# A change to a kernel

A Trainium2 kernel in raw Bass. Each change is traced through the code before it is run; then its result is given, and at the end why.

## The inputs

From the reference program:

~~~python
D_MODEL = 1024
BATCH = 1
SEQ = 256
DEPTH = 2
MEM_LEN = 256
POOL_WIDTH = D_MODEL // 2
POOL_GROUPS = 4
POOL_WINDOWS = (2, 4, 8, 16)
POOL_GROUP_IN = POOL_WIDTH // POOL_GROUPS
POOL_GROUP_OUT = D_MODEL // POOL_GROUPS
CONV_WIDTH = D_MODEL // 2
CONV_KERNEL = 31
IN_COLS = POOL_WIDTH + 2 * CONV_WIDTH + 2 * D_MODEL
N_XHEADS = 4
XHEAD_DIM = D_MODEL // N_XHEADS
D_FF = 2816
N_EXPERTS = 8
TOP_K = 2
N_DENSE = (DEPTH + 1) // 2
N_MOE = DEPTH // 2
EPS = 1e-6
kernel_name = "hybrid_pool_conformer_xattn_moe_trunk"
_drawn_inputs = setup_inputs
def setup_inputs(seed: int = 0) -> dict:
    key = jax.random.key(seed)
    ks = iter(jax.random.split(key, 32))
    f32 = jnp.float32
    def w(shape, fan_in):
        return jax.random.normal(next(ks), shape, f32) * (fan_in ** -0.5)
    def gain(shape):
        return 1.0 + 0.01 * jax.random.normal(next(ks), shape, f32)
    def bias(shape):
        return 0.01 * jax.random.normal(next(ks), shape, f32)
    return {
        "x": jax.random.normal(next(ks), (BATCH, SEQ, D_MODEL), f32),
        "mem": jax.random.normal(next(ks), (BATCH, MEM_LEN, D_MODEL), f32),
        "g_mix": gain((DEPTH, D_MODEL)),
        "w_in": w((DEPTH, D_MODEL, IN_COLS), D_MODEL),
        "w_pool": w((DEPTH, POOL_GROUPS, POOL_GROUP_IN, POOL_GROUP_OUT), POOL_GROUP_IN),
        "pool_scale": 1.0 + 0.02 * jax.random.normal(next(ks), (DEPTH, D_MODEL), f32),
        "w_dw": w((DEPTH, CONV_KERNEL, 1, CONV_WIDTH), CONV_KERNEL),
        "b_dw": bias((DEPTH, CONV_WIDTH)),
        "conv_ln_g": gain((DEPTH, CONV_WIDTH)),
        "conv_ln_b": bias((DEPTH, CONV_WIDTH)),
        "w_conv_out": w((DEPTH, CONV_WIDTH, D_MODEL), CONV_WIDTH),
        "w_mix_out": w((DEPTH, D_MODEL, D_MODEL), D_MODEL),
        "g_xattn": gain((DEPTH, D_MODEL)),
        "g_mem": gain((DEPTH, D_MODEL)),
        "w_xq": w((DEPTH, D_MODEL, D_MODEL), D_MODEL),
        "w_xkv": w((DEPTH, D_MODEL, 2 * D_MODEL), D_MODEL),
        "w_xo": w((DEPTH, D_MODEL, D_MODEL), D_MODEL),
        "g_ffn": gain((DEPTH, D_MODEL)),
        "w_ffn_gu": w((N_DENSE, D_MODEL, 2 * D_FF), D_MODEL),
        "w_ffn_down": w((N_DENSE, D_FF, D_MODEL), D_FF),
        "w_router": w((N_MOE, D_MODEL, N_EXPERTS), D_MODEL),
        "b_router": bias((N_MOE, N_EXPERTS)),
        "w_moe_gu": w((N_MOE, N_EXPERTS, D_MODEL, 2 * D_FF), D_MODEL),
        "w_moe_down": w((N_MOE, N_EXPERTS, D_FF, D_MODEL), D_FF),
        "g_final": gain((D_MODEL,)),
    }
def setup_inputs(seed=0):
    import zlib
    import numpy as np
    out = dict(_drawn_inputs(seed))
    spreads = {}
    factors = {'g_mix': 3.067,
     'conv_ln_g': 6.317,
     'conv_ln_b': 4.026,
     'g_xattn': 8.0,
     'g_mem': 8.0,
     'g_final': 185.002,
     'g_ffn': 8.0,
     'b_router': 64.0}
    for name, (base, spread) in spreads.items():
        noise = np.random.default_rng([zlib.crc32(name.encode()), seed]).standard_normal(out[name].shape)
        drawn = base * np.exp(spread * noise) if base else spread * noise
        out[name] = jnp.asarray(drawn.astype(out[name].dtype))
    for name, factor in factors.items():
        out[name] = (out[name] * factor).astype(out[name].dtype)
    return out
~~~

## The kernel

This version passes the check below. Parts that the changes do not touch are left out, as marked.

~~~python
from contextlib import ExitStack
import concourse.bass as bass
from concourse import mybir
F32 = mybir.dt.float32
F32R = mybir.dt.float32r
I32 = mybir.dt.int32
ALU = mybir.AluOpType
ACT = mybir.ActivationFunctionType
X_AXIS = mybir.AxisListType.X
P = 128
EPS = 1e-6
UNIT = 2048
RING_A = 4
RING_M = 11
# ... lines 15 to 19 left out
        self.before = {}
        self.last = [None] * 8
    def add(self, label, bank):
        self.used[bank] += 1
        assert label not in self.of, label
        self.of[label] = (bank, self.used[bank])
        self.before[label], self.last[bank] = self.last[bank], label
def stream_plan(depth, n_blocks):
    units = []
    for L in range(depth):
        units += [("a", L, 0), ("b", L, 0), ("a", L, 1), ("b", L, 1), ("pin", L, 0), ("pin", L, 1)]
        units += [("gate", L, j) for j in range(8)]
        units += [("wpool", L, 0)]
        units += [("k", L, j) for j in range(4)]
        units += [("v", L, j) for j in range(3)]
        units += [("cout", L, j) for j in range(2)]
        units += [("mix", L, j) for j in range(4)]
        units += [("q", L, j) for j in range(4)]
        units += [("v", L, 3)]
        units += [("xo", L, j) for j in range(4)]
        if L % 2 == 0:
            units += ffn_units(L, n_blocks)
    return units
def ffn_units(L, n_blocks):
    units = []
    for b in range(n_blocks):
        units += [("gu", L, 2 * b), ("gu", L, 2 * b + 1)]
# ... lines 47 to 52 stand in the diff
    DEPTH, D = g_mix.shape
    S = x.shape[1]
    KC = D // P
    NT = S // P
    CW = w_dw.shape[3]
    CC = CW // P
# ... lines 59 to 64 left out
    FF = w_ffn_down.shape[1]
    FB = 256
    NB = FF // FB
    NE = w_moe_gu.shape[1]
    VROWS = 4 * DEPTH * KC + DEPTH * KC + 3 * DEPTH * CC
    assert (D, S, CW, DEPTH, NE) == (1024, 256, 512, 2, 8) and NB * FB == FF and VROWS <= P
# ... lines 71 to 77 stand in the diff
    plan.add(("vec",), 0)
    def norm_id(kind, L):
        return {"mix": (0, 4), "mem": (1, 1), "xattn": (2, 5), "ffn": (3, 6), "final": (7, 7)}[kind][L]
    def plan_norm(kind, L, at=(4, 5, 6, 7), pieces=range(4)):
        for b in pieces:
            plan.add(("norm", norm_id(kind, L), b), at[b])
    V_BANK, COUT_BANK, MIX_BANK = (6, 0), 2, (6, 4)
    plan_norm("mix", 0)
    for (kind, L, j) in units:
        if kind in ("a", "b"):
# ... lines 88 to 100 left out
        elif kind in ("mix", "xo") and j % 2 == 0:
# ... lines 102 to 117 left out
        if (kind, j) in (("mix", 2), ("q", 0)):
# ... lines 119 to 121 left out
        if (kind, L, j) in (("xo", 1, 3), ("gu", 0, 0)):
# ... lines 123 to 131 left out
        if kind == "gu" and j % 2 == 1:
            plan.add(("hT", L, j // 2), 2)
            if j == 1:
                for t in range(NT):
                    for n in range(2):
                        plan.add(("ffn", L, n, t), 4 + 2 * n + t)
        if kind == "down" and j == NB - 1:
            plan_norm("mix", 1)
    plan.add(("logitsT",), 0)
# ... lines 141 to 155 stand in the diff
        if b == 1:
            per.add(("PT",), 7)
        if b:
            per.add(("hT", b - 1), 2)
        if b == 1:
# ... lines 161 to 167 stand in the diff
        def sb(name, shape, dt=F32):
            return ctx.enter_context(nc.sbuf_tensor(name, shape, dt))
        def sem(name):
            return ctx.enter_context(nc.semaphore(name))
        bank = [ctx.enter_context(nc.psum_tensor(f"bank{b}", [P, 512], F32)) for b in range(8)]
        bank_full = [sem(f"bank_full{b}") for b in range(8)]
        arena = sb("arena", [P, RING_M * UNIT])
        raw = [arena[:, s * UNIT:(s + 1) * UNIT] for s in range(RING_M)]
        at = RING_A * UNIT
        def carve(n):
            nonlocal at
            at += n
            assert at <= RING_M * UNIT
# ... lines 181 to 209 left out
        XH = sb("XH", [P, KC, S], F32R)
        XL = sb("XL", [P, KC, S], F32R)
        MH = sb("MH", [P, KC * S], F32R)
        ML = sb("ML", [P, KC * S], F32R)
# ... lines 214 to 216 left out
        xnl = ML[:, :].rearrange("p (t d) -> p t d", t=NT)
        SH = sb("SH", [P, CC, S], F32R)
        SL = sb("SL", [P, CC, S], F32R)
        yh = SH[:, :, :].rearrange("p (n a) s -> p n (a s)", n=2)
        yl = SL[:, :, :].rearrange("p (n a) s -> p n (a s)", n=2)
        sh = sb("sh", [P, 4, FB])
# ... lines 223 to 233 stand in the diff
        iota = sb("iota", [P, P])
        vec = sb("vec", [P, VROWS + DEPTH * TAPS * CC])
        icnt = sb("icnt", [P, CC, PPAD])
        m16 = sb("m16", [P, CC, PPAD])
        ss = sb("ss", [P, 8, NT, 2])
        mhalf = sb("mhalf", [P, NT])
        vv = sb("vv", [P, 8, NT])
        rs = sb("rs", [P, 8, NT])
        wr = sb("wr", [P, KC, NE])
        wrh = sb("wrh", [P, KC, NE], F32R)
# ... lines 244 to 250 stand in the diff
        LOG, F1, L2, F2, SEL, COM, TMP, PRI, SC = (lg[:, i] for i in range(9))
        m12 = sb("m12", [P, 8, NT])
        slotT = sb("slotT", [P, NT, 2 * NE + 1])
        combT = sb("combT", [P, NT, 2 * NE])
        cur = sb("cur", [P, 2, NT])
        tokid = sb("tokid", [P, NT])
        idx = sb("idx", [P, 1], I32)
        xrows = nc.dram_tensor("xrows", [S, D], F32).ap()
        xg = xn[:, 0, :]
# ... lines 260 to 262 left out
        GC = {"mix": 0, "xattn": DEPTH * KC, "mem": 2 * DEPTH * KC, "ffn": 3 * DEPTH * KC}
        PS0 = 4 * DEPTH * KC
        BD0 = PS0 + DEPTH * KC
# ... lines 266 to 274 left out
        raw_landed = [sem(f"raw_landed{s}") for s in range(RING_M)]
# ... lines 276 to 292 left out
        zc_ready, z_ready, z_hi, z_lo, x_add, kT_ready, v_ready, qT_ready = (sem(n) for n in (
# ... lines 294 to 296 left out
        silu_done, h_ready, hT_hi, hT_lo = (sem(n) for n in ("silu_done", "h_ready", "hT_hi", "hT_lo"))
# ... lines 298 to 300 left out
        tok_ready, xrows_out, idx_ready, xg_in, gather_go = (sem(n) for n in (
            "token_ids", "xrows_stored", "idx_ready", "rows_gathered", "gather_go"))
        nit_ready, cur_ready, PM_ready, PMr_ready, PT_ready, g_hi, g_lo, y_hi, y_lo, out_ready, stored = (
            sem(n) for n in ("nit_ready", "cur_ready", "PM_ready", "PMr_ready", "PT_ready", "gather_hi",
# ... lines 305 to 310 left out
        def mfull(label, it):
            b, k = per.of[label]
            return bank_full[b], it * per.used[b] + (base[b] + k)
        def bk(label):
            return bank[(plan.of.get(label) or per.of.get(label))[0]]
        def last_result(kind, L, j):
# ... lines 317 to 326 left out
            if kind == "down" and j == NB - 1:
                return ("ffn", L, 1, NT - 1)
            return None
        n_used, used_at = 0, []
        for u in units:
# ... lines 332 to 347 stand in the diff
            return unit_used, it * used_per + (off * used_per + used_base + moe_used[i % NM])
        XN = {("mix", 0): 0, ("mem", 0): 1, ("mix", 1): 2, ("ffn", 1): 3}
        def xadd(L, stage, i):
            return 12 * L + {"mix": 0, "xo": 4, "ffn": 8}[stage] + i + 1
        def read(label):
# ... lines 353 to 367 left out
            return {
# ... lines 369 to 380 left out
                "pT": lambda h: (pT_ready, 4 * L + h + 1),
                "pv": lambda h: (o_lo, 4 * L + h + 1),
                "gu": lambda b, t: (h_ready, 2 * b + t + 1),
                "hT": lambda b: (hT_lo, b + 1),
            }[kind](*r[1:])
# ... lines 386 to 393 stand in the diff
                "rowsT": lambda b: (g_lo, 2, 4 + b + 1),
                "scatter": lambda q: (x_add, 4, xadd(1, "ffn", q)),
            }[kind](*r)
            return s, it * n + (k - n * back)
        def wsrc(kind, L, j):
# ... lines 399 to 418 left out
        def wdst(kind, slot):
            r = raw[slot]
            if kind in ("a", "b", "pin", "gate", "k", "q"):
                return r.rearrange("p (k n) -> p k n", k=8)
            if kind == "wpool":
                return r[:, 0:1024].rearrange("p (g n) -> p g n", g=4)
            if kind == "gu":
                return r.rearrange("p (k s f) -> p k s f", k=4, s=2)
            if kind == "down":
                return r.rearrange("p (k n) -> p k n", k=2)
            return r.rearrange("p (k n) -> p k n", k=4)
        def gathered(b):
            return bank[GATHER_BANK[b]][:, :].rearrange("p (c s) -> p c s", c=2)[:, :, 0:P]
        def rows_T(b):
            return bank[ROWS_BANK[b]][:, :].rearrange("p (c s) -> p c s", c=4)
# ... lines 434 to 437 left out
        def _(sp):
            for t in range(NT):
                sp.dma_start(xs[:, t, :], x[0].rearrange("(t p) d -> p t d", p=P)[:, t]).then_inc(x_in[t], 16)
            sp.dma_start(wdst("a", 0), wsrc(*units[0])).then_inc(raw_landed[0], 16)
            r = 0
            for src in (g_mix, g_xattn, g_mem, g_ffn, pool_scale, b_dw, conv_ln_g, conv_ln_b):
                v = src.rearrange("l (k p) -> (l k) p", p=P)
                sp.dma_start(rows[r:r + v.shape[0], 0, :], v).then_inc(rows_in, 16)
                r += v.shape[0]
            sp.dma_start(rows[0:TAPS * CC, 1:1 + DEPTH, :],
                         w_dw.rearrange("l k o (c p) -> (k o c) l p", p=P)).then_inc(rows_in, 16)
            sp.dma_start(brow[:, :], b_router).then_inc(rows_in, 16)
            for n, (kind, L, j) in list(enumerate(units))[1:]:
                if n >= RING_A:
                    sp.wait_ge(lo_ready, n - RING_A + 1)
                dst, src = wdst(kind, n % RING_A), wsrc(kind, L, j)
                if kind == "gu":
                    for s in range(2):
                        sp.dma_start(dst[:, :, s, :], src[:, :, s, :]).then_inc(raw_landed[n % RING_A], 16)
# ... lines 457 to 475 stand in the diff
                    sp.wait_ge(lo_ready, last_dense[i] + 1)
                elif i == RING_A:
                    sp.wait_ge(s_lo, CC * DEPTH)
                    sp.wait_ge(o_lo, 4 * DEPTH)
                load_expert_unit(0, i)
            for i in range(RING_M, NM):
                sp.wait_ge(lo_ready, NA + i - RING_M + 1)
                load_expert_unit(0, i)
            sp.wait_ge(nit_ready, 1)
            n = sp.value_load(n_it[0:1, 0:1], min_val=NE, max_val=2 * NE)
            with sp.Fori(1, n) as it:
                for i in range(NM):
                    sp.wait_ge(lo_ready, it * NM + (NA + i - RING_M + 1))
                    load_expert_unit(it % NE, i)
            for i in range(2):
                sp.wait_ge(lo_ready, n * NM + (NA + i - RING_M + 1))
                sp.sem_inc(raw_landed[i], 32)
            for t in range(NT):
                sp.wait_ge(out_ready, t + 1)
                sp.dma_start(out[0].rearrange("(t p) d -> p t d", p=P)[:, t], xn[:, t]).then_inc(stored, 16)
            sp.wait_ge(stored, 16 * NT)
        LANDS = {"gu": 32}
        landed = [0] * RING_M
        dense_landed = []
        for n, (kind, L, j) in enumerate(units):
            landed[n % RING_A] += LANDS.get(kind, 16)
# ... lines 502 to 508 stand in the diff
        def _(pool):
            g = nc.gpsimd
            g.memset(ident[:, :], 0.0).then_inc(c_id0, 1)
            g.memset(upper[:, :], 1.0).then_inc(c_id0, 1)
            g.memset(ones[:, :], 1.0).then_inc(c_one, 1)
            pool.wait_ge(c_id0, 2)
            g.affine_select(out=ident[:, :], in_=ident[:, :], compare_op=ALU.not_equal, fill=1.0, base=0,
# ... lines 516 to 536 left out
            for L in range(DEPTH):
# ... lines 538 to 553 left out
                for c in range(CC):
                    w, w0 = views[c + 1]
                    g.tensor_tensor(m16[:, c, :], w[:, c - w0, PPAD:2 * PPAD], icnt[:, c, :],
                                    ALU.mult).then_inc(pool_step, 1)
                    g.tensor_scalar(w[:, c - w0, 2 * PPAD:], w[:, c - w0, 2 * PPAD:], 1.0 / WINDOWS[c], None,
                                    ALU.mult).then_inc(pool_step, 1)
                pool.wait_ge(pool_step, o + 2 + 3 * CC)
                for c in range(CC):
                    w, w0 = views[c + 1]
                    g.tensor_tensor(w[:, c - w0, PPAD:2 * PPAD], m16[:, c, :], pu[:, c, PPAD:2 * PPAD],
                                    ALU.subtract).then_inc(pool_step, 1)
                    g.tensor_tensor(w[:, c - w0, 2 * PPAD:], w[:, c - w0, 2 * PPAD:], pu[:, c, 2 * PPAD:],
                                    ALU.subtract).then_inc(pool_step, 1)
# ... lines 567 to 585 left out
        def _(act):
# ... lines 587 to 597 left out
            def squares(N, src, pieces, ready):
                for i, (m, t) in enumerate(pieces):
                    act.wait_ge(*ready(i, t))
                    ms = slice(m * 512, m * 512 + 512)
# ... lines 602 to 633 left out
            for n, (kind, L, j) in enumerate(units):
# ... lines 635 to 724 left out
                if (kind, L, j) == ("xo", 1, 0):
                    act.dma_start(gain_rows, g_ffn[1:2, :].to_broadcast([P, D])).then_inc(grow_in, 16)
                    act.wait_ge(router_in, 16)
                    a.activation(wrh[:, :, :], wr[:, :, :], ACT.Copy).then_inc(wr_hi, 1)
                if (kind, j) == ("v", 3):
                    v_copies(L, 1)
                    for h in range(NH):
                        act.wait_ge(*full(("pT", L, h)))
                        a.activation(pT[:, 2 * h:2 * h + 2, :],
                                     bk(("pT", L, h))[:, :].rearrange("p (c s) -> p c s", c=2),
                                     ACT.Copy).then_inc(pT_ready, 1)
                    for h in range(NH):
                        act.wait_ge(*full(("pv", L, h)))
                        a.activation(XH[:, 2 * h:2 * h + 2, :],
                                     bk(("pv", L, h))[:, :].rearrange("p (c s) -> p c s", c=2),
                                     ACT.Copy).then_inc(o_hi, 1)
                if (kind, L, j) == ("xo", 1, 3):
                    act.wait_ge(*full(("logitsT",)))
                    a.activation(lgT[:, :], bk(("logitsT",))[0:NE, 0:S], ACT.Copy).then_inc(lgT_ready, 1)
                    def xn_hi(t):
                        act.wait_ge(xn_ready, 2 * XN["ffn", 1] + t + 1)
                        a.activation(xnh[:, t], xn[:, t], ACT.Copy).then_inc(xnh_ready, 1)
# ... lines 747 to 751 left out
                    a.activation(cnts[:, 3:4], cnts[:, 2:3], ACT.Silu).then_inc(tab_ready, 1)
                    xn_hi(1)
                if kind == "gu" and j % 2 == 1:
                    act.wait_ge(rstd_ready, norm_id("ffn", 0) + 1)
                    for t in range(NT):
                        act.wait_ge(*full(("gu", L, j // 2, t)))
                        if j > 1:
                            act.wait_ge(h_ready, 2 * (j // 2))
                        a.activation(sg[:, t, :], bk(("gu", L, j // 2, t))[:, 0:FB], ACT.Silu,
                                     scale=rs[:, norm_id("ffn", 0), t:t + 1]).then_inc(silu_done, 1)
                    if j == 1:
                        act.wait_ge(*full(("hT", L, 0)))
                        a.activation(hTh[:, :, :], bk(("hT", L, 0))[:, :].rearrange("p (c s) -> p c s", c=2),
                                     ACT.Copy).then_inc(hT_hi, 1)
                if kind == "down" and j < NB - 1:
                    act.wait_ge(*full(("hT", L, j + 1)))
                    a.activation(hTh[:, :, :], bk(("hT", L, j + 1))[:, :].rearrange("p (c s) -> p c s", c=2),
                                 ACT.Copy).then_inc(hT_hi, 1)
# ... lines 770 to 773 left out
            def gather_hi(banks, at_full):
                for b in banks:
                    act.wait_ge(*at_full(b))
                    a.activation(XH[:, 2 * b:2 * b + 2, 0:P], gathered(b), ACT.Copy).then_inc(g_hi, 1)
            gather_hi(range(4), lambda b: full(("gather", b)))
            act.wait_ge(nit_ready, 1)
            n = act.value_load(n_it[0:1, 0:1], min_val=NE, max_val=2 * NE)
            with act.Fori(0, n) as it:
                act.wait_ge(tab_ready, it + 1)
                a.activation(cnts[:, 3:4], cnts[:, 2:3], ACT.Silu).then_inc(tab_ready, 1)
                def hi_m(i):
                    s = (i % NM) % RING_M
                    extra = per_slot[s] if i >= NM else 0
                    act.wait_ge(raw_landed[s], it * per_slot[s] + (landed_base[s] + extra + moe_landed[i % NM]))
                    act.wait_ge(*mthrough(i - HL, it))
# ... lines 789 to 820 stand in the diff
        @block.vector
        def _(dve):
            v = nc.vector
            dve.wait_ge(c_cnt0, 1 + CC)
            v.reciprocal(icnt[:, :, :], m16[:, :, :]).then_inc(c_cnt, 1)
            def lo(n):
                dve.wait_ge(hi_ready, n + 1)
                s = raw[n % RING_A] if n < NA else raw[(n - NA) % RING_M]
                w = width(n)
                v.tensor_tensor(WL[:, n % HL, 0:w], s[:, 0:w], WH[:, n % HL, 0:w].bitcast(F32),
                                ALU.subtract).then_inc(lo_ready, 1)
# ... lines 832 to 835 left out
            def norm_scale(N, src):
                norm_var(N)
                dve.wait_ge(rstd_ready, N + 1)
                for t in range(NT):
                    v.tensor_scalar(xn[:, t], src[:, t], rs[:, N, t:t + 1], None, ALU.mult).then_inc(xn_ready, 1)
# ... lines 841 to 851 left out
            def conv_taps(L, count):
                for _ in range(count):
# ... lines 854 to 859 left out
                    if k == 0:
                        if c % 2 == 0:
                            dve.wait_ge(cu_ready, 2 * L + half + 1)
                        v.tensor_scalar(acc[:, c, :], cu[:, c, 0:S], tap(L, 0, c), col(BD0, L, CC, c),
                                        ALU.mult, ALU.add).then_inc(conv_step, 1)
                    else:
                        dve.wait_ge(conv_step, conv_n[0] - 1)
                        v.scalar_tensor_tensor(acc[:, c, :], cu[:, c, k:k + S], tap(L, k, c), acc[:, c, :],
                                               ALU.mult, ALU.add).then_inc(conv_step, 1)
                    conv_n[0] += 1
            def add_x(L, stage, kind, halves):
                for m in halves:
                    for t in range(NT):
                        label = (kind, L, m, t)
                        dve.wait_ge(*full(label))
                        v.tensor_tensor(xs[:, t, m * 512:m * 512 + 512], xs[:, t, m * 512:m * 512 + 512],
                                        bk(label)[:, :], ALU.add).then_inc(x_add, 1)
# ... lines 877 to 879 left out
            v.tensor_copy(vec[:, 0:VROWS], bank[0][:, 0:VROWS]).then_inc(c_cnt, 1)
# ... lines 881 to 1091 left out
            ins.then_inc(PM_ready, 1)
            for t in range(NT):
                dve.wait_ge(xnh_ready, t + 1)
                v.tensor_tensor(xnl[:, t], xn[:, t], xnh[:, t].bitcast(F32),
                                ALU.subtract).then_inc(xnl_ready, 1)
# ... lines 1097 to 1102 left out
            v.tensor_scalar(n_it[:, :], cnts[0:1, 1:2], float(NE), None, ALU.add).then_inc(nit_ready, 1)
            lo(NA + 1)
            def select():
                for t in range(NT):
                    ins = v.tensor_scalar(PM[:, t, :], iota[:, :], cur[:, 0, t:t + 1], None, ALU.is_equal)
                ins.then_inc(PM_ready, 1)
            def gather_lo(banks, want):
                for b in banks:
                    dve.wait_ge(g_hi, want(b))
                    v.tensor_tensor(XL[:, 2 * b:2 * b + 2, 0:P], gathered(b),
                                    XH[:, 2 * b:2 * b + 2, 0:P].bitcast(F32), ALU.subtract).then_inc(g_lo, 1)
# ... lines 1114 to 1120 left out
            for c in range(2):
                v.tensor_tensor(combT[:, :, c * NE:c * NE + NE], COM, TMP, ALU.add).then_inc(route, 1)
# ... lines 1123 to 1127 left out
            v.memset(PT.bitcast(F32), 0.0).then_inc(PT_ready, 1)
            v.memset(cur[:, 1, :], 0.0).then_inc(cur_ready, 1)
            dve.sem_inc(idx_ready, 1)
            dve.wait_ge(nit_ready, 1)
            n = dve.value_load(n_it[0:1, 0:1], min_val=NE, max_val=2 * NE)
            def scatter_add(it):
                for r in range(4):
                    m, t = divmod(r, 2)
                    dve.wait_ge(*mfull(("scatter", r), it))
                    xv = xs[:, t, m * 512:m * 512 + 512]
                    v.scalar_tensor_tensor(xv, bank[SC_BANK[r]][:, :], cur[:, 1, t:t + 1], xv,
                                           ALU.mult, ALU.add).then_inc(x_add, 1)
            with dve.Fori(0, n) as it:
                def lo_m(i):
                    dve.wait_ge(hi_ready, it * NM + (NA + i + 1))
# ... lines 1143 to 1183 stand in the diff
                                            ALU.subtract).then_inc(y_lo, 1)
            scatter_add(n)
            N = norm_id("final", 0)
            norm_var(N)
            dve.wait_ge(rstd_ready, N + 1)
            dve.wait_ge(gfin_in, 16)
            for t in range(NT):
                v.scalar_tensor_tensor(xn[:, t, :], xs[:, t, :], rs[:, N, t:t + 1], gain_rows, ALU.mult,
                                       ALU.mult).then_inc(out_ready, 1)
        @block.tensor
        def _(pe):
            te = nc.tensor
# ... lines 1196 to 1201 left out
            def mm3(out, ah, al, bh, bl, start, stop):
                te.matmul(out, ah, bh, start=start, stop=False)
                te.matmul(out, ah, bl, start=False, stop=False)
                return te.matmul(out, al, bh, start=False, stop=stop)
# ... lines 1206 to 1221 left out
            def x_T(kind, L, stage, m):
                N, pieces = norm_id(kind, L), (2 * m, 2 * m + 1)
                ps = {b: claim(("norm", N, b)) for b in pieces}
                for t in range(NT):
                    pe.wait_ge(x_add, xadd(L, stage, 2 * m + t))
# ... lines 1227 to 1243 left out
            def feature_major(n, label, right_h, right_l, k_chunks, cols, ready=None):
                wh, wl = split(n)
                wh = wh.rearrange("p (k n) -> p k n", k=k_chunks)
                wl = wl.rearrange("p (k n) -> p k n", k=k_chunks)
# ... lines 1248 to 1260 left out
            def q_part(L, j, c, chunks):
                wh, wl = split(index["q", L, j])
                wh = wh.rearrange("p (k n) -> p k n", k=KC)
                wl = wl.rearrange("p (k n) -> p k n", k=KC)
# ... lines 1265 to 1272 left out
            def token_major(n, kind, L, j, left_h, left_l, ready=None):
                wh, wl = split(n)
                wh = wh.rearrange("p (k n) -> p k n", k=4)
                wl = wl.rearrange("p (k n) -> p k n", k=4)
                m, kh = divmod(j, 2)
                for t in range(NT):
                    label = (kind, L, m, t)
                    ps = claim(label) if kh == 0 else bk(label)
                    ts = slice(t * P, t * P + P)
                    for k in range(4):
                        kk = 4 * kh + k
# ... lines 1284 to 1291 left out
            for n, (kind, L, j) in enumerate(units):
# ... lines 1293 to 1297 left out
                elif kind == "wpool":
                    pe.wait_ge(pooled_lo, 2 * L + 2)
                    wh, wl = split(n)
# ... lines 1301 to 1349 left out
                elif kind == "gu":
                    b = j // 2
                    wh, wl = split(n)
                    wh = wh.rearrange("p (k n) -> p k n", k=4)
                    wl = wl.rearrange("p (k n) -> p k n", k=4)
                    for t in range(NT):
                        label = ("gu", L, b, t)
                        ps = claim(label) if j % 2 == 0 else bk(label)
                        ts = slice(t * P, t * P + P)
                        for k in range(4):
                            kk = 4 * (j % 2) + k
# ... lines 1361 to 1370 left out
                elif kind == "down":
                    pe.wait_ge(hT_lo, j + 1)
                    wh, wl = split(n)
                    wh = wh.rearrange("p (k n) -> p k n", k=2)
                    wl = wl.rearrange("p (k n) -> p k n", k=2)
                    for t in range(NT):
                        for m in range(2):
                            label = ("ffn", L, m, t)
                            ps = claim(label) if j == 0 else bk(label)
                            for k in range(2):
                                ts = slice(t * P, t * P + P)
                                ms = slice(m * 512, m * 512 + 512)
# ... lines 1383 to 1458 left out
            def gather(b, first=False):
# ... lines 1460 to 1468 left out
                ins.then_inc(bank_full[GATHER_BANK[b]], 1)
# ... lines 1470 to 1475 left out
            for b in (2, 3, 4, 7):
                pe.wait_ge(*read(plan.last[b]))
            n = pe.value_load(n_it[0:1, 0:1], min_val=NE, max_val=2 * NE)
            def claim_m(label, it):
                prev = per.before[label]
                back = prev is None
                pe.wait_ge(*mread(prev or per.last[per.of[label][0]], back, it))
                return bank[per.of[label][0]]
            def done_m(ins, label):
                ins.then_inc(bank_full[per.of[label][0]], 1)
            def scatter(it):
                pe.wait_ge(PT_ready, it + 1)
                for r in range(4):
# ... lines 1489 to 1563 stand in the diff
        "w_ffn_down", "w_router", "b_router", "w_moe_gu", "w_moe_down", "g_final"]
def kernel(**inputs):
    import numpy as np
    import concourse.bacc as bacc
    from concourse.bass_utils import run_bass_kernel_spmd
# ... lines 1569 to 1578 left out
~~~

## The check

Each version is built for the chip and then run in the instruction-level simulator with its race detector on. The run must end, and the outputs must be finite and agree with the reference within bounds. A version can fail by a data race, a semaphore race, a deadlock, NaN or inf, wrong values, a read of memory that it has not written, or a refusal by the build. The simulator fills memory that was never written with NaN and refuses most reads of bytes that still belong to an earlier tile.

## Change 1, to the kernel above

~~~diff
--- before.py
+++ after.py
@@ -47,6 +47,13 @@
         if b:
             units += [("down", L, b - 1)]
     return units + [("down", L, n_blocks - 1)]
+def expert_units(widths):
+    units = []
+    for b, w in enumerate(widths):
+        units += [("gu", b, q) for q in range(w // 128)]
+        if b:
+            units += [("down", b - 1, r) for r in range(widths[b - 1] // 256)]
+    return units + [("down", len(widths) - 1, r) for r in range(widths[-1] // 256)]
 def trunk(nc, x, mem, g_mix, w_in, w_pool, pool_scale, w_dw, b_dw, conv_ln_g, conv_ln_b, w_conv_out,
           w_mix_out, g_xattn, g_mem, w_xq, w_xkv, w_xo, g_ffn, w_ffn_gu, w_ffn_down, w_router,
           b_router, w_moe_gu, w_moe_down, g_final, out):
@@ -71,7 +78,10 @@
     units = stream_plan(DEPTH, NB)
     NA = len(units)
     index = {u: n for n, u in enumerate(units)}
-    moe = [(kind, i) for kind, _, i in ffn_units(1, NB)]
+    MW = [512] * (FF // 512) + [FF % 512]
+    MB = len(MW)
+    assert MW[-1] == 256
+    moe = expert_units(MW)
     NM = len(moe)
     assert NM % RING_M == 0 and NM % HL == 0
     plan = BankPlan()
@@ -141,15 +151,18 @@
     plan.add(("logits",), 5)
     plan.add(("rank",), 2)
     plan.add(("count",), 3)
-    GATHER_BANK = (5, 6, 0, 1)
+    GATHER_BANK = (0, 1, 5, 6)
     for b in range(4):
         plan.add(("gather", b), GATHER_BANK[b])
     base = list(plan.used)
     per = BankPlan()
+    G_BANK, U_BANK = (0, 5), (1, 6)
     SC_BANK = (5, 6, 7, 2)
-    ROWS_BANK = (5, 6)
-    for b in range(NB):
-        per.add(("gu", b), b % 2)
+    ROWS_BANK = (6, 7)
+    for b in range(MB):
+        per.add(("g", b), G_BANK[b % 2])
+        if MW[b] == 512:
+            per.add(("u", b), U_BANK[b % 2])
         if b == 0:
             for r in range(4):
                 per.add(("scatter", r), SC_BANK[r])
@@ -161,7 +174,7 @@
             per.add(("y", 0), 3)
             per.add(("y", 1), 4)
     per.add(("idx",), 7)
-    per.add(("hT", NB - 1), 2)
+    per.add(("hT", MB - 1), 2)
     for b in range(2):
         per.add(("rowsT", b), ROWS_BANK[b])
     with ExitStack() as ctx:
@@ -223,11 +236,15 @@
         sg = sh[:, 0:2, :]
         hh = sh[:, 2:4, :]
         gain_rows = sh[:, :, :].rearrange("p a b -> p (a b)")
-        PM = sh[:, 3, :].rearrange("p (t s) -> p t s", t=NT)
+        sgm = sh[:, 0:2, :].rearrange("p a b -> p (a b)")
+        hhm = sh[:, 2:4, :].rearrange("p a b -> p (a b)")
+        PM = sb("PM", [P, NT, P])
         hTh = sb("hTh", [P, 2, S], F32R)
         hTl = sb("hTl", [P, 2, S], F32R)
         PMr = hTh[:, 1, :].rearrange("p (t s) -> p t s", t=NT)
-        PT = hTl[:, 1, :]
+        hThm = hTh[:, :, :].rearrange("p a b -> p (a b)")
+        hTlm = hTl[:, :, :].rearrange("p a b -> p (a b)")
+        PT = XH[:, 0:NT, P:2 * P]
         ident = sb("ident", [P, P])
         upper = sb("upper", [P, P])
         ones = sb("ones", [P, P])
@@ -244,7 +261,7 @@
         wrl = sb("wrl", [P, KC, NE], F32R)
         brow = sb("brow", [1, NE])
         bias = sb("bias", [P, NE])
-        lgT = sb("lgT", [NE, S])
+        lgT = PM[0:NE, :, :].rearrange("p a b -> p (a b)")
         rq = sb("rq", [P, NT])
         unused = sb("unused", [P, 4])
         lg = sb("lg", [P, 9, NT, NE])
@@ -332,16 +349,20 @@
             n_used += last_result(*u) is None
             used_at.append(n_used)
         used_base, n_used, moe_used = n_used, 0, []
-        for (kind, j) in moe:
-            n_used += (kind == "gu" and j % 2 == 0) or (kind == "down" and j < NB - 1)
+        def moe_result(i):
+            kind, b, q = moe[i]
+            if kind == "gu" and q == MW[b] // 128 - 1:
+                return ("u", b) if MW[b] == 512 else ("g", b)
+            return ("y", 1) if (kind, b) == ("down", MB - 1) else None
+        for i in range(NM):
+            n_used += moe_result(i) is None
             moe_used.append(n_used)
         used_per = n_used
         def through(n):
             label = last_result(*units[n])
             return full(label) if label else (unit_used, used_at[n])
         def mthrough(i, it):
-            off, (kind, j) = i // NM, moe[i % NM]
-            label = ("gu", j // 2) if kind == "gu" and j % 2 else ("y", 1) if (kind, j) == ("down", NB - 1) else None
+            off, label = i // NM, moe_result(i % NM)
             if label:
                 b, k = per.of[label]
                 return bank_full[b], it * per.used[b] + (off * per.used[b] + base[b] + k)
@@ -386,8 +407,9 @@
         def mread(label, back, it):
             kind, *r = label
             s, n, k = {
-                "gu": lambda b: (h_ready, NB, 2 * NB + b + 1),
-                "hT": lambda b: (hT_lo, NB, NB + b + 1),
+                "g": lambda b: (h_ready, MB, 2 * NB + b + 1),
+                "u": lambda b: (h_ready, MB, 2 * NB + b + 1),
+                "hT": lambda b: (hT_lo, MB, NB + b + 1),
                 "PT": lambda: (PT_ready, 1, 1),
                 "y": lambda m: (y_lo, 2, 2 + m + 1),
                 "idx": lambda: (idx_ready, 1, 2),
@@ -457,19 +479,19 @@
                 else:
                     sp.dma_start(dst, src).then_inc(raw_landed[n % RING_A], 16)
             def load_expert_unit(e, i):
-                kind, j = moe[i]
+                kind, b, q = moe[i]
                 s = i % RING_M
-                dst = wdst(kind, s)
                 if kind == "gu":
                     w = w_moe_gu[0].rearrange("e (k p) (s f) -> e p k s f", p=P, s=2)
-                    k0, f0 = 4 * (j % 2), (j // 2) * FB
+                    ks, f0, fw = KC * 128 // MW[b], b * 512, MW[b]
+                    dst = raw[s].rearrange("p (k s f) -> p k s f", s=2, f=fw)
                     for h in range(2):
-                        src = w[bass.ds(e, 1), :, k0:k0 + 4, h, f0:f0 + FB].rearrange("o p k f -> (o p) k f")
+                        src = w[bass.ds(e, 1), :, ks * q:ks * q + ks, h, f0:f0 + fw].rearrange("o p k f -> (o p) k f")
                         sp.dma_start(dst[:, :, h, :], src).then_inc(raw_landed[s], 16)
                 else:
                     w = w_moe_down[0].rearrange("e (b k p) n -> e b p k n", k=2, p=P)
-                    src = w[bass.ds(e, 1), j].rearrange("o p k n -> (o p) k n")
-                    sp.dma_start(dst, src).then_inc(raw_landed[s], 16)
+                    src = w[bass.ds(e, 1), 2 * b + q].rearrange("o p k n -> (o p) k n")
+                    sp.dma_start(wdst("down", s), src).then_inc(raw_landed[s], 16)
             last_dense = {i: max(n for n in range(NA) if n % RING_A == i) for i in range(RING_A)}
             for i in (0, 3, 1, 4, 5, 2, *range(6, RING_M)):
                 if i < RING_A:
@@ -502,7 +524,7 @@
             dense_landed.append(landed[n % RING_A])
         landed_base = list(landed)
         moe_landed, per_slot = [], [0] * RING_M
-        for i, (kind, j) in enumerate(moe):
+        for i, (kind, b, q) in enumerate(moe):
             per_slot[i % RING_M] += LANDS.get(kind, 16)
             moe_landed.append(per_slot[i % RING_M])
         @block.gpsimd
@@ -789,32 +811,31 @@
                     a.activation(WH[:, (NA + i) % HL, :], raw[s], ACT.Copy).then_inc(hi_ready, 1)
                 def hT_hi_m(b):
                     act.wait_ge(*mfull(("hT", b), it))
-                    a.activation(hTh[:, 0, :], bank[2][:, 0:2 * P], ACT.Copy).then_inc(hT_hi, 1)
-                for i, (kind, j) in enumerate(moe):
+                    a.activation(hThm[:, 0:MW[b]], bank[2][:, 0:MW[b]], ACT.Copy).then_inc(hT_hi, 1)
+                def rows_hi(b):
+                    act.wait_ge(*mfull(("rowsT", b), it))
+                    a.activation(XH[:, 4 * b:4 * b + 4, 0:P], rows_T(b), ACT.Copy).then_inc(g_hi, 1)
+                for i, (kind, b, q) in enumerate(moe):
                     hi_m(i + 2)
-                    b = j // 2
-                    if kind == "gu" and j % 2 == 0 and b >= 1:
+                    if kind == "gu" and q == 0 and b >= 1:
                         hT_hi_m(b - 1)
-                    if kind == "gu" and j == 3:
+                    if (kind, b, q) == ("gu", 0, 2):
                         act.wait_ge(*mfull(("PT",), it))
-                        act.wait_ge(x_add, it * 4 + xadd(1, "ffn", 3))
-                        a.activation(PT, bank[7][:, 0:S], ACT.Copy).then_inc(PT_ready, 1)
-                    if kind == "gu" and j % 2 == 1:
-                        act.wait_ge(*mfull(("gu", b), it))
-                        act.wait_ge(h_ready, it * NB + (2 * NB + b))
-                        a.activation(sg[:, 0, :], bank[b % 2][:, 0:FB], ACT.Silu).then_inc(silu_done, 1)
-                    if kind == "down" and j == NB - 2:
-                        hT_hi_m(NB - 1)
-                        for b in range(2):
-                            act.wait_ge(*mfull(("rowsT", b), it))
-                            a.activation(XH[:, 4 * b:4 * b + 4, 0:P], rows_T(b), ACT.Copy).then_inc(g_hi, 1)
-                    if kind == "down" and j == NB - 1:
+                        a.activation(PT, bank[7][:, 0:S].rearrange("p (t s) -> p t s", t=NT), ACT.Copy).then_inc(PT_ready, 1)
+                    if kind == "gu" and q == MW[b] // 128 - 1:
+                        act.wait_ge(*mfull(("g", b), it))
+                        act.wait_ge(h_ready, it * MB + (2 * NB + b))
+                        a.activation(sgm[:, 0:MW[b]], bank[G_BANK[b % 2]][:, 0:MW[b]], ACT.Silu).then_inc(silu_done, 1)
+                    if (kind, b, q) == ("down", MB - 2, 0):
+                        hT_hi_m(MB - 1)
+                        rows_hi(0)
+                    if (kind, b, q) == ("down", MB - 2, 1):
+                        rows_hi(1)
+                    if (kind, b) == ("down", MB - 1):
                         for m in range(2):
                             act.wait_ge(*mfull(("y", m), it))
                             a.activation(yh[:, m, :], bank[3 + m][:, :], ACT.Copy).then_inc(y_hi, 1)
-            act.wait_ge(h_ready, n * NB + 2 * NB)
-            act.wait_ge(PM_ready, n + 1)
-            act.wait_ge(idx_ready, n + 1)
+            act.wait_ge(h_ready, n * MB + 2 * NB)
             act.dma_start(gain_rows, g_final.rearrange("(o d) -> o d", o=1).to_broadcast([P, D])
                           ).then_inc(gfin_in, 16)
             squares(norm_id("final", 0), xs, BY_HALF, lambda i, t: (x_add, n * 4 + xadd(1, "ffn", i)))
@@ -1143,41 +1164,45 @@
                     v.tensor_tensor(WL[:, (NA + i) % HL, :], raw[(i % NM) % RING_M],
                                     WH[:, (NA + i) % HL, :].bitcast(F32), ALU.subtract).then_inc(lo_ready, 1)
                 def hT_lo_m(b):
-                    dve.wait_ge(hT_hi, it * NB + (NB + b + 1))
-                    v.tensor_tensor(hTl[:, 0, :], bank[2][:, 0:2 * P], hTh[:, 0, :].bitcast(F32),
+                    dve.wait_ge(hT_hi, it * MB + (NB + b + 1))
+                    v.tensor_tensor(hTlm[:, 0:MW[b]], bank[2][:, 0:MW[b]], hThm[:, 0:MW[b]].bitcast(F32),
                                     ALU.subtract).then_inc(hT_lo, 1)
-                for i, (kind, j) in enumerate(moe):
+                def rows_lo(b):
+                    dve.wait_ge(g_hi, it * 2 + (4 + b + 1))
+                    v.tensor_tensor(XL[:, 4 * b:4 * b + 4, 0:P], rows_T(b),
+                                    XH[:, 4 * b:4 * b + 4, 0:P].bitcast(F32),
+                                    ALU.subtract).then_inc(g_lo, 1)
+                for i, (kind, b, q) in enumerate(moe):
                     lo_m(i + 2)
-                    b = j // 2
-                    if kind == "gu" and j == 0:
+                    if (kind, b, q) == ("gu", 0, 0):
                         dve.wait_ge(cur_ready, it * 2 + 1)
                         scatter_add(it)
-                    if kind == "gu" and j % 2 == 0 and b >= 1:
+                    if kind == "gu" and q == 0 and b >= 1:
                         hT_lo_m(b - 1)
-                    if kind == "gu" and j % 2 == 1:
-                        dve.wait_ge(silu_done, it * NB + (2 * NB + b + 1))
-                        v.tensor_tensor(hh[:, 0, :], sg[:, 0, :], bank[b % 2][:, FB:2 * FB],
-                                        ALU.mult).then_inc(h_ready, 1)
-                    if kind == "gu" and j == 2 * 4 + 1:
+                    if kind == "gu" and q == MW[b] // 128 - 1:
+                        dve.wait_ge(silu_done, it * MB + (2 * NB + b + 1))
+                        if MW[b] == 512:
+                            dve.wait_ge(*mfull(("u", b), it))
+                        up = bank[U_BANK[b % 2]][:, :] if MW[b] == 512 else bank[G_BANK[b % 2]][:, MW[b]:2 * MW[b]]
+                        v.tensor_tensor(hhm[:, 0:MW[b]], sgm[:, 0:MW[b]], up, ALU.mult).then_inc(h_ready, 1)
+                    if (kind, b, q) == ("gu", 2, 0):
                         v.tensor_copy(cur[:, 0, :], slotT[:, :, bass.ds(it + 1, 1)].rearrange("p t o -> p (t o)")
                                       ).then_inc(cur_ready, 1)
                         v.tensor_copy(cur[:, 1, :], combT[:, :, bass.ds(it, 1)].rearrange("p t o -> p (t o)")
                                       ).then_inc(cur_ready, 1)
-                    if kind == "gu" and j == 2 * 7 + 1:
+                    if (kind, b, q) == ("gu", 2, 1):
                         dve.wait_ge(cur_ready, it * 2 + 3)
                         dve.wait_ge(PT_ready, it + 2)
                         select()
-                    if kind == "gu" and j == 2 * 9 + 1:
+                    if (kind, b, q) == ("gu", 3, 1):
                         dve.wait_ge(*mfull(("idx",), it))
                         v.tensor_copy(idx[:, :], bank[7][:, 0:1]).then_inc(idx_ready, 1)
-                    if kind == "down" and j == NB - 2:
-                        hT_lo_m(NB - 1)
-                        for b in range(2):
-                            dve.wait_ge(g_hi, it * 2 + (4 + b + 1))
-                            v.tensor_tensor(XL[:, 4 * b:4 * b + 4, 0:P], rows_T(b),
-                                            XH[:, 4 * b:4 * b + 4, 0:P].bitcast(F32),
-                                            ALU.subtract).then_inc(g_lo, 1)
-                    if kind == "down" and j == NB - 1:
+                    if (kind, b, q) == ("down", MB - 2, 0):
+                        hT_lo_m(MB - 1)
+                        rows_lo(0)
+                    if (kind, b, q) == ("down", MB - 2, 1):
+                        rows_lo(1)
+                    if (kind, b) == ("down", MB - 1):
                         for m in range(2):
                             dve.wait_ge(y_hi, it * 2 + (m + 1))
                             v.tensor_tensor(yl[:, m, :], bank[3 + m][:, :], yh[:, m, :].bitcast(F32),
@@ -1489,75 +1514,88 @@
                     m, t = divmod(r, 2)
                     pe.wait_ge(y_lo, it * 2 + (m + 1))
                     ps = claim_m(("scatter", r), it)
-                    ts = slice(t * P, t * P + P)
-                    te.matmul(ps[:, :], PT[:, ts], yh[:, m, :], start=True, stop=False)
-                    done_m(te.matmul(ps[:, :], PT[:, ts], yl[:, m, :], start=False, stop=True), ("scatter", r))
+                    te.matmul(ps[:, :], PT[:, t, :], yh[:, m, :], start=True, stop=False)
+                    done_m(te.matmul(ps[:, :], PT[:, t, :], yl[:, m, :], start=False, stop=True), ("scatter", r))
             with pe.Fori(0, n) as it:
                 def hT_m(b):
-                    pe.wait_ge(h_ready, it * NB + (2 * NB + b + 1))
+                    pe.wait_ge(h_ready, it * MB + (2 * NB + b + 1))
                     ps = claim_m(("hT", b), it)
-                    for c in range(2):
-                        ins = te.transpose(ps[:, c * P:c * P + P], hh[:, 0, c * P:c * P + P], ident[:, :])
+                    for c in range(MW[b] // P):
+                        ins = te.transpose(ps[:, c * P:c * P + P], hhm[:, c * P:c * P + P], ident[:, :])
                     done_m(ins, ("hT", b))
-                for i, (kind, j) in enumerate(moe):
-                    if kind == "gu" and j == 0:
-                        pe.wait_ge(g_lo, it * 2 + 4)
-                    if kind == "down":
-                        pe.wait_ge(hT_lo, it * NB + (NB + j + 1))
+                def rows_m(b):
+                    pe.wait_ge(xg_in, it * 16 + 16)
+                    ps = claim_m(("rowsT", b), it)
+                    for c in range(4):
+                        ins = te.transpose(ps[:, c * P:c * P + P], xg[:, (4 * b + c) * P:(4 * b + c) * P + P],
+                                           ident[:, :])
+                    done_m(ins, ("rowsT", b))
+                for i, (kind, b, q) in enumerate(moe):
+                    if (kind, b, q) == ("gu", 0, 0):
+                        pe.wait_ge(g_lo, it * 2 + 3)
+                    if kind == "down" and q == 0:
+                        pe.wait_ge(hT_lo, it * MB + (NB + b + 1))
                     pe.wait_ge(lo_ready, it * NM + (NA + i + 1))
                     wh, wl = WH[:, (NA + i) % HL, :], WL[:, (NA + i) % HL, :]
                     if kind == "gu":
-                        b = j // 2
-                        wh = wh.rearrange("p (k n) -> p k n", k=4)
-                        wl = wl.rearrange("p (k n) -> p k n", k=4)
-                        ps = claim_m(("gu", b), it) if j % 2 == 0 else bank[b % 2]
-                        for k in range(4):
-                            kk = 4 * (j % 2) + k
-                            ins = mm3(ps[:, :], XH[:, kk, 0:P], XL[:, kk, 0:P], wh[:, k, :], wl[:, k, :],
-                                      kk == 0, kk == KC - 1)
-                        if j % 2:
-                            done_m(ins, ("gu", b))
-                        else:
+                        fw, ks = MW[b], KC * 128 // MW[b]
+                        ends = q == fw // 128 - 1
+                        if q == 0:
+                            claim_m(("g", b), it)
+                            if fw == 512:
+                                claim_m(("u", b), it)
+                        ga, ua = bank[G_BANK[b % 2]], bank[U_BANK[b % 2]]
+                        for k in range(ks):
+                            kk = ks * q + k
+                            xh, xl, first, last = XH[:, kk, 0:P], XL[:, kk, 0:P], kk == 0, kk == KC - 1
+                            o = k * 2 * fw
+                            ins = mm3(ga[:, :], xh, xl, wh[:, o:o + 512], wl[:, o:o + 512], first, last)
+                            if last:
+                                done_m(ins, ("g", b))
+                            if fw == 512:
+                                ins = mm3(ua[:, :], xh, xl, wh[:, o + 512:o + 1024], wl[:, o + 512:o + 1024],
+                                          first, last)
+                                if last:
+                                    done_m(ins, ("u", b))
+                        if not ends:
                             ins.then_inc(unit_used, 1)
-                        if j == 0:
+                        if (b, q) == (0, 0):
+                            pe.wait_ge(g_lo, it * 2 + 4)
                             scatter(it)
                     else:
                         wh = wh.rearrange("p (k n) -> p k n", k=2)
                         wl = wl.rearrange("p (k n) -> p k n", k=2)
+                        first, last = (b, q) == (0, 0), b == MB - 1
                         for m in range(2):
-                            ps = claim_m(("y", m), it) if j == 0 else bank[3 + m]
+                            ps = claim_m(("y", m), it) if first else bank[3 + m]
                             ms = slice(m * 512, m * 512 + 512)
                             for k in range(2):
-                                ks = slice(k * P, k * P + P)
-                                ins = mm3(ps[:, :], hTh[:, 0, ks], hTl[:, 0, ks], wh[:, k, ms], wl[:, k, ms],
-                                          j == 0 and k == 0, j == NB - 1 and k == 1)
-                            if j == NB - 1:
+                                ks = slice((2 * q + k) * P, (2 * q + k) * P + P)
+                                ins = mm3(ps[:, :], hThm[:, ks], hTlm[:, ks], wh[:, k, ms], wl[:, k, ms],
+                                          first and k == 0, last and k == 1)
+                            if last:
                                 done_m(ins, ("y", m))
-                        if j < NB - 1:
+                        if not last:
                             ins.then_inc(unit_used, 1)
-                    if kind == "gu" and j == 2:
+                    if (kind, b, q) == ("gu", 0, 1):
                         ps = claim_m(("PT",), it)
                         for t in range(NT):
                             ins = te.transpose(ps[:, t * P:t * P + P], PM[:, t, :], ident[:, :])
                         done_m(ins, ("PT",))
-                    if kind == "gu" and j % 2 == 0 and j:
-                        hT_m(j // 2 - 1)
-                    if kind == "gu" and j == 2 * 9:
+                    if kind == "gu" and q == 0 and b:
+                        hT_m(b - 1)
+                    if (kind, b, q) == ("gu", 3, 0):
                         pe.wait_ge(PM_ready, it + 2)
                         ps = claim_m(("idx",), it)
                         for t in range(NT):
                             ins = te.matmul(ps[:, 0:1], PM[:, t, :], tokid[:, t:t + 1], start=t == 0,
                                             stop=t == NT - 1)
                         done_m(ins, ("idx",))
-                    if kind == "down" and j == NB - 2:
-                        hT_m(NB - 1)
-                        pe.wait_ge(xg_in, it * 16 + 16)
-                        for b in range(2):
-                            ps = claim_m(("rowsT", b), it)
-                            for c in range(4):
-                                ins = te.transpose(ps[:, c * P:c * P + P],
-                                                   xg[:, (4 * b + c) * P:(4 * b + c) * P + P], ident[:, :])
-                            done_m(ins, ("rowsT", b))
+                    if (kind, b, q) == ("down", MB - 2, 0):
+                        hT_m(MB - 1)
+                        rows_m(0)
+                    if (kind, b, q) == ("down", MB - 2, 1):
+                        rows_m(1)
             scatter(n)
 _INS = ["x", "mem", "g_mix", "w_in", "w_pool", "pool_scale", "w_dw", "b_dw", "conv_ln_g", "conv_ln_b",
         "w_conv_out", "w_mix_out", "g_xattn", "g_mem", "w_xq", "w_xkv", "w_xo", "g_ffn", "w_ffn_gu",
~~~

### Trace

1. Hunks in order.
   - `expert_units` is new. `MW = [512]*5 + [256]`, `MB = 6`.
   - The gather banks become (0,1,5,6). `G_BANK` is (0,5), `U_BANK` is (1,6), `ROWS_BANK` is (6,7). The labels are now g/u.
   - `sgm`/`hhm` cover all of `sh`. `PM` is its own tensor and `lgT` is a view of it. `hThm`/`hTlm` are 512 wide. `PT` moves into `XH[:, 0:NT, P:2P]`.
   - `moe_result`, `mthrough` and `mread` are recounted.
   - The expert DMA shapes change.
   - ACT loses the `x_add` wait before PT and the `PM_ready`/`idx_ready` waits before the gain DMA.
   - DVE gets a `u` wait and moved steps.
   - PE gets a weaker `g_lo` wait, two-bank accumulation and split row transposes.

2. Unit list. gu gives 5*4+2 = 22 and down gives 5*2+1 = 11, so NM = 33 as before, and 33 % 11 = 0. The indices are gu0 0-3, gu1 4-7, d0 8-9, gu2 10-13, d1 14-15, gu3 16-19, d2 20-21, gu4 22-25, d3 26-27, gu5 28-29, d4 30-31, d5 32. Units 0 and 1 are both gu, so the closing `sem_inc(raw_landed[i], 32)` still matches `moe_landed[0]` and `moe_landed[1]` of 32.

3. DMA shapes. For width 512, `ks = 8*128/512 = 2`, so a slot is 2*2*512 = 2048. For width 256, ks = 4 and the slot is 4*2*256 = 2048. With b = 5, f0 = 2560 and the end is 2816 = FF. Down uses block `2*b + q`, 0 to 10. PE reads `o = k*2*fw`: 0 and 1024 for the wide case, with up at o+512. The narrow case takes 512 columns holding gate and up. All accesses are inside the slot and in the right layout.

4. `unit_used`. PE increments for gu units that are not ends (22-6 = 16) and for down units that are not last (10), 26 in all. `moe_result(i) is None` also counts 33-6-1 = 26. At a wide end, `u` is incremented after the last matmul of the unit, so waiting for `u` covers every read of WH. The unit before the first, index -1, still maps to ("y",1) as in the old table.

5. PSUM order per trip.
   - Bank 0: g0,g2,g4. Bank 1: u0,u2,u4.
   - Bank 5: scatter0,g1,g3,g5. Bank 6: scatter1,u1,u3,rowsT0.
   - Bank 7: scatter2,PT,idx,rowsT1. Bank 2: scatter3,hT0..hT5. Banks 3 and 4: y.
   
   g0 waits for g4 one trip back: `it*6 + 22+5-6 = it*6+21`. The previous trip reaches (it-1)*6+27 there, the same number. Silu reads bank g after g is full while PE may still write u, but that is another bank. DVE waits for `mfull(("u", b))` before reading it.

6. First trip. Does the weaker `g_lo >= 3` let PE overwrite a gather? g0 and u0 use banks 0 and 1, now gathers 0 and 1. ACT converts in `range(4)` order, and the first unit reads XH chunks 0 and 1, which are gather 0. The DVE call of `gather_lo` is left out, so its order is not shown. Scatter uses banks 5 and 6 (gathers 2 and 3). The claim of scatter1 asks only g_lo 3, but `pe.wait_ge(g_lo, it * 2 + 4)` stands just before `scatter(it)`. That line closes it. In later trips g_lo it*2+3 means rows 0, which covers chunks 0 to 3.

7. hTh overwrite. `hT_m(5)` is issued within d4 q=0, and ACT then writes `hThm[:, 0:256]` while d4 q=1 is still to run. That unit reads columns `(2q+k)*P` = 256 to 512, which are disjoint from the write. d4 q=0 read 0 to 256 before the hT5 transposes, and the Trainium skill's TensorE page says matmuls complete in program order, so hT5's bank_full covers those reads. d5 waits for hT_lo `it*6+17`, hT5's own count. For middle blocks, hT_m(b-1) runs in gu b q=0, after both units of d(b-2).

8. sg/hh. ACT writes `sgm` for b after h_ready `it*6+22+b`, the previous multiply. DVE writes `hhm` for b after silu b. That follows g full for b, hence follows the hT_m(b-1) transposes on PE. With b = 5 there are two units: transposes in q=0 and g full in q=1. The order holds.

9. PT. Its new bytes are XH columns 128-255 of chunks 0 and 1; expert data uses columns 0-127. The `v.memset` first writes it after routing. Routing rests on logits, so PE reads of XH for the router have completed. The removed `x_add` wait had protected PT from a write during scatter. PE issues scatter(it) in unit 0 and the PT transposes in unit 1, so `mfull(("PT",))` implies the scatter matmuls have read it. Bank 7 was claimed after scatter2 was read. Both reasons for the wait are covered.

10. PM and lgT. lgT is written by ACT and read by PE before logits are full. The first PM write depends on those logits through DVE. Inside the loop, select at (2,1) waits PT_ready it+2, so the transposes have read PM. PE's idx at (3,0) waits PM_ready it+2. That also covers the claim of idx, whose own PT_ready it+1 is weak. PMr in hTh is read by gathers that precede hT0 on PE. The PMr copy line is left out. `PM` adds 1 KiB and the old `lgT` frees 1 KiB, a net of zero.

11. Gain DMA. PM has left `sh`, so the PM and idx waits have no bytes to guard. The last DVE multiply is covered by h_ready n*6+22. The last PE read of hh (hT5) is covered because ACT passed `hT_hi_m(MB - 1)`.

12. Rows. rowsT0 claims after u3 is read and rowsT1 after idx_ready it+2. Both are issued after gu5, so overwriting XH and XL chunks is safe. g_hi and g_lo go 5, 6 on the first trip, as awaited. Pool's gather loop is left out.

13. Cycles.
   - Step 2: ACT needs unit 1 and then PT. PE's PT needs scatter2 read, which DVE does at step 0 once lo(2) is done, and hi(2) precedes that.
   - Step 3: hi(5) waits for unit 2; silu waits for unit 3, whose lo came at step 1.
   - Step 4: PE's hT0 needs h_ready from DVE step 3.
   - Step 30: hT5 needs the h of step 29, and rows 0 needs the DMA, whose idx was copied at step 17.
   - Step 31: rows 1 follows.
   - Step 32: y_hi follows hi(34), which waits for unit 31.
   
   No cycle is seen. After n trips, scatter(n) claims g5, rows 0, rows 1 and hT5 at counts that have been reached.

14. Operands. The silu output is 512 fp32 from one bank. The multiply has only one PSUM input. Two open groups, g and u, lie in different banks, so first-matmul clears do not meet. Each matmul is at most 512 columns.

15. Weighing. No printed line yields a fault. The riskiest access is the hThm overwrite between the two d4 units, closed by the slice `(2 * q + k) * P`. Next is the g_lo 3 start, closed by the later wait for 4. Left-out lines on Pool and on the use of PM keep some doubt. The forecast is a pass.

Verdict before the run: it passes the check (chance of passing: 82 in 100).

### Result

The version passed the check.

## Why change 1 passed

A near version failed with a data race:

~~~text
PsumBankConflict: PSUM bank conflict (core 0): PE WRITE(bank1) and the earlier Activation READ(bank1) both use PSUM bank 1, partitions 0-31, and nothing orders them: the earlier instruction is Activation instruction #367 and engine PE is only synchronized with Activation instructions through #366.
Prior Instruction I-1748 : ACT Activation wait:S[bank_full1]>=28 out=[dt.float32r@XH_set+1536:[[2048, 128], [256, 2], [1, 128]]] in=[dt.float32@bank1_set:[[512, 128], [256, 2], [1, 128]], 0, 1, 0] func=ActivationFunctionType.Copy  update:S[gather_hi]++1
[cut]
~~~

From that version to this one:

~~~diff
--- before.py
+++ after.py
@@ -152,5 +152,5 @@
     plan.add(("rank",), 2)
     plan.add(("count",), 3)
-    GATHER_BANK = (5, 6, 0, 1)
+    GATHER_BANK = (0, 1, 5, 6)
     for b in range(4):
         plan.add(("gather", b), GATHER_BANK[b])
@@ -1532,6 +1532,6 @@
                     done_m(ins, ("rowsT", b))
                 for i, (kind, b, q) in enumerate(moe):
-                    if (kind, b) == ("gu", 0) and q in (0, 2):
-                        pe.wait_ge(g_lo, it * 2 + (3 + q // 2))
+                    if (kind, b, q) == ("gu", 0, 0):
+                        pe.wait_ge(g_lo, it * 2 + 3)
                     if kind == "down" and q == 0:
                         pe.wait_ge(hT_lo, it * MB + (NB + b + 1))
@@ -1561,4 +1561,5 @@
                             ins.then_inc(unit_used, 1)
                         if (b, q) == (0, 0):
+                            pe.wait_ge(g_lo, it * 2 + 4)
                             scatter(it)
                     else:
~~~

The tightest place is the first trip's start. Unit (0, 0) opens accumulation in bank 0 (`g`, 0) and bank 1 (`u`, 0) after only `pe.wait_ge(g_lo, it * 2 + 3)`. The claims do not help: their `h_ready` count of 21 says nothing about gathers.

With `GATHER_BANK = (0, 1, 5, 6)`, three low halves mean gathers 0 and 1 have been read, so banks 0 and 1 are free. Gather 3 sits in bank 6. Scatter writes banks 5 and 6 only after `pe.wait_ge(g_lo, it * 2 + 4)`, which stands before `scatter(it)` and also covers the reads of XH chunks 6 and 7.

The near version had `GATHER_BANK = (5, 6, 0, 1)`, with the wait for 4 only at q = 2. The message's Activation writes `XH_set+1536`, chunk 6 (6 × 256), which is gather 3, and reads bank 1. PE was ordered only through #366, likely gather 2's copy. The conflicting PE write is likely the first `u` matmul.

The rule comes from the message and the PSUM page: two engines' accesses to one bank and quadrant must be ordered.

On a chip. No chip run of this version is shown, and a pass in the simulator leaves that open.

The trace in hindsight. The forecast was right. Step 6 decided it: banks 0 and 1 hold gathers 0 and 1, and the wait for 4 guards scatter in banks 5 and 6.

Step 15 says the start at 3 is "closed by the later wait for 4". PE writes banks 0 and 1 before that wait. What closes them is the count 3 with the new bank order; the 4 closes bank 6 and chunks 6 and 7. Step 15 also ranked this place second.

Recounted and sound: 33 units, 26 `unit_used`, 21 for g0's claim, 17 for d5's `hT_lo`.

Step 13's pairs, hi(5) with unit 2 and hi(34) with unit 31, assume HL = 3, which is not printed. Step 6 leaves the `gather_lo` call unseen, and step 12 Pool's loop. The pass settles these doubts for the simulator.

To carry over. When the first wait before a loop covers only some producers, map each PSUM bank the next matmuls write to the producer last read from it, and check that the awaited count includes that reader. A claim on a loop counter may be met on the first trip without covering the prologue's readers.
